# A change to a kernel

A Trainium2 kernel in raw Bass. Each change is traced through the code before it is run; then its result is given, and at the end why.

## The inputs

From the reference program:

~~~python
D_MODEL = 1024
BATCH = 1
SEQ = 256
DEPTH = 2
N_A = DEPTH // 2
N_B = DEPTH - N_A
CONV_WIDTH = 31
FFN_CONV_WIDTH = 3
D_FF = 2816
N_HEADS = 8
HEAD_DIM = D_MODEL // N_HEADS
WINDOWS = (128, 512, 2048)
DILATIONS = (1, 4, 16)
N_GROUPS = len(WINDOWS)
Q_WIDTH = N_GROUPS * N_HEADS * HEAD_DIM
BLOCK = 128
EPS = 1e-6
NEG_INF = -1e30
DEPTH_2 = 1
GRID_W = 64
CTX_LEN = 256
NH_M = 4
DQK_M = D_MODEL // 8
DV_M = D_MODEL // 4
MLSTM_CHUNK = 128
NH_D = 8
DH_D = D_MODEL // 16
Q_BLOCK = 128
ROPE_BASE = 10000.0
N_EXPERTS = 32
TOP_K = 4
D_FF_2 = D_MODEL
SWIGLU_LIMIT = 7.0
SWIGLU_ALPHA = 1.702
EXPERT_BLOCK = 128
NORM_EPS = 1e-6
SPLIT_SIZES = (NH_M * DQK_M, NH_M * DQK_M, NH_M * DV_M, 4 * NH_M, NH_M * DV_M,
               NH_D * 2 * DH_D, NH_D * 2 * DH_D, NH_D * 2 * DH_D, D_MODEL, D_MODEL)
IN_COLS = sum(SPLIT_SIZES)
_drawn_inputs = setup_inputs
def setup_inputs(seed=0):
    out = dict(first_inputs(seed))
    for name, value in second_inputs(seed + 1).items():
        if name != "x":
            out[name + "_2"] = value
    return out
def setup_inputs(seed=0):
    import zlib
    import numpy as np
    out = dict(_drawn_inputs(seed))
    spreads = {}
    factors = {'ffn_post_g': 3.363,
     'cm_b_in': 4.267,
     'cm_ln_b': 4.022,
     'kv_norm_g': 3.891,
     'ffn_dw_b': 4.194,
     'ctx_2': 2.962,
     'ada_b_2': 4.351,
     'norm1_g_2': 8.0,
     'norm2_g_2': 8.0,
     'mlstm_gate_b_2': 2.883,
     'mlstm_norm_g_2': 121.211,
     'diff_lambda_2': 8.0,
     'diff_norm_g_2': 40.819,
     'router_b_2': 36.247,
     'exp_b1_2': 38.282,
     'exp_b2_2': 200.0,
     'final_norm_g_2': 26.968}
    for name, (base, spread) in spreads.items():
        noise = np.random.default_rng([zlib.crc32(name.encode()), seed]).standard_normal(out[name].shape)
        drawn = base * np.exp(spread * noise) if base else spread * noise
        out[name] = jnp.asarray(drawn.astype(out[name].dtype))
    for name, factor in factors.items():
        out[name] = (out[name] * factor).astype(out[name].dtype)
    return out
~~~

## The kernel

This version passes the check below. Parts that the changes do not touch are left out, as marked.

~~~python
from contextlib import ExitStack
import numpy as np
import concourse.bass as bass
from concourse import mybir
P = 128
T = 256
D = 1024
KT = D // P
D_FF = 2816
FT = D_FF // P
TAPS = 31
GROUPS = 3
# ... lines 13 to 25 left out
WORK = 4
# ... lines 27 to 30 left out
SCALE_D = float(64 ** -0.5)
LAM_INIT = 0.8 - 0.6
# ... lines 33 to 37 left out
SCHEDULE = [
    ("cm_in", 8, 8), ("cm_out", 4, 4),
# ... lines 40 to 47 left out
FIRST_UNIT, SLABS_OF, UNITS_OF = {}, {}, {}
LOADS = []
_u = 0
for _n, _k, _w in SCHEDULE:
    FIRST_UNIT[_n], SLABS_OF[_n], UNITS_OF[_n] = _u, _k, _w
    _u += _w
    for _i in range(_k):
# ... lines 55 to 59 left out
        elif _n == "kv" and _i % 2:
            LOADS.append(("ada", _i // 2 + ADA_EARLY))
SLAB_AT = {_at: _g for _g, _at in enumerate(LOADS)}
DENSE_SLABS, UNITS = len(LOADS), _u
PARAMS = [("mix_pre", 16), ("mix_post", 16), ("ffn_pre", 16), ("ffn_post", 16), ("cm_b_in", 16),
          ("cm_dw", TAPS * 8), ("cm_dw_b", 8), ("cm_ln_g", 8), ("cm_ln_b", 8), ("cm_b_out", 8),
# ... lines 66 to 73 left out
CONSTS = [("ident", 128), ("ones", 128), ("mean1024", 128), ("mean256", 128), ("mean128", 128),
# ... lines 75 to 89 left out
def constants():
# ... lines 91 to 94 left out
    put("ident", (i == j) * 1.0)
# ... lines 96 to 127 left out
class Steps:
    def __init__(self, eng, sem):
        self.eng, self.sem, self.n, self.base = eng, sem, 0, 0
# ... lines 131 to 134 left out
    def ended(self, upto=None):
        self.eng.wait_ge(self.sem, self.base + (self.n if upto is None else upto))
    def __call__(self, ins):
        self.do(ins)
        self.ended()
def build(nc, d_x, d_ctx, d_par, d_con, d_mmask, d_rows, d_gatew, d_routerw, d_b1, d_b2, d_cond, d_dense, d_experts, d_out):
    ctx = ExitStack()
    with ctx:
# ... lines 143 to 145 left out
        for kind, count, stages in (
                ("sq", KT, norms + ["hm", "do", "n10", "n11"]), ("sum", 1, norms + ["n10", "n11"]),
                ("root", 1, norms + ["n10", "n11"]), ("x", KT, ["n1", "n3", "n6", "n8", "n11"]),
                ("h", KT, ["n0", "n2", "n4", "n5", "n7", "n11"]), ("h", KT, ["ln", "nc", "n9", "n10"]),
                ("p", KT, ["nc", "n9", "n10"]), ("tap", 2 * FT, ["ffn0", "ffn1"]), ("silu", FT, ["ffn0", "ffn1"]),
                ("act", FT, ["ffn0", "ffn1"]), ("out_slab", FT // 2, ["ffn0", "ffn1"])):
            for i, s in enumerate(stages):
                shared[f"{s}_{kind}"] = (f"{kind}_from_{stages[0]}_on", i * count)
        def before(name):
            return shared.get(name, (name, 0))[1]
        def sem(name):
            name = shared.get(name, (name, 0))[0]
            if name not in sems:
                sems[name] = ctx.enter_context(nc.semaphore(name))
            return sems[name]
        def sb(name, n, parts=P):
            return ctx.enter_context(nc.sbuf_tensor(name, [parts, n], F32))
# ... lines 163 to 167 left out
        rows = sb("rows", NROW)
        arena_n = 29400
        arena = sb("arena", arena_n)
        small = sb("small", 512)
        banks = [ctx.enter_context(nc.psum_tensor(f"bank{i}", [P, 512], F32)) for i in range(8)]
        def C(name, n=128, at=0):
            return con[:, CON[name] + at:CON[name] + at + n]
        def par_col(name, i):
            return par[:, PAR[name] + i:PAR[name] + i + 1]
        def area(at, n):
            assert at + n <= arena_n, (at, n)
            return arena[:, at:at + n]
        def tiles(ap, c):
            return ap.rearrange("p (c t) -> p c t", c=c)
        ident, ones = C("ident"), C("ones")
        H = tiles(area(0, 2048), KT)
        SQ = tiles(area(2048, 2048), KT)
        RS = area(4096, 512)
        TMP = area(4608, 1024)
        NB = 5632
        PADW = TAPS - 1 + T
# ... lines 189 to 196 stand in the diff
        F_ACT = tiles(area(NB + 1536, FT * T), FT)
        K_T = tiles(area(NB, 24 * T), 24)
        V_T = tiles(area(NB + 6144, 24 * T), 2)
        Q_T = tiles(area(NB + 12288, 24 * T), 24)
        MERGED = H
        A_S = [area(NB + 18432 + 1152 * i, 1152) for i in range(2)]
        A_P = [area(NB + 20736 + 1152 * i, 1152) for i in range(2)]
        A_PT = area(4096, 1152)
        A_SM = [area(NB + 23040 + 16 * i, 16) for i in range(2)]
        CSR = tiles(area(NB + 18432, 2048), 2)
        JUNK = tiles(area(NB + 20480, 3072), 3)
        UC = tiles(area(NB, 2048), KT)
        MQ = tiles(area(NB + 2048, 1024), 4)
        MK = tiles(area(NB + 3072, 2048), 4)
        MV = tiles(area(NB + 5120, 4096), 4)
        HM = tiles(area(NB + 9216, 2048), KT)
        DQ = tiles(area(NB + 11264, 2048), KT)
        DK = tiles(area(NB + 13312, 4096), KT)
        DV = tiles(area(NB + 17408, 4096), 4)
        DO = tiles(area(NB + 21504, 2048), KT)
        CT = DO
# ... lines 218 to 237 left out
        GL, LN, SGM = (tiles(area(NB + 5120 + 512 * i, 512), 2) for i in range(3))
# ... lines 239 to 250 left out
        SR = [area(MO + 64 + 64 * i, 64) for i in range(9)]
# ... lines 252 to 265 left out
        DMX, DNM, DDEN, DREC = ([small[:, 288 + 8 * i + 4 * b:292 + 8 * i + 4 * b] for b in range(2)] for i in range(4))
# ... lines 267 to 280 left out
        def unit_half(eng, u, halves):
            eng.wait_ge(sem(f"read{u % UNIT_BANKS}"), 2 * (u // UNIT_BANKS) + halves)
# ... lines 283 to 287 left out
        def units_read(eng, name):
            last = FIRST_UNIT[name] + UNITS_OF[name]
            for u in range(last - UNIT_BANKS, last):
                unit_half(eng, u, 2)
# ... lines 292 to 295 left out
        def slab_used(eng, g):
# ... lines 297 to 299 left out
            elif name == "gb":
                eng.wait_ge(sem("gb_done"), 2 * i + 2)
            elif UNITS_OF[name]:
                unit_ready(eng, FIRST_UNIT[name] + ((i + 1) * UNITS_OF[name] - 1) // SLABS_OF[name])
# ... lines 304 to 308 left out
        def passes(eng, body, first=None):
            with eng.Fori(0 if first is None else first, PAIRS) as p:
# ... lines 311 to 319 left out
        for i in range(2):
            second.append((FIRST_UNIT["mq"] + i, [MQ[:, 2 * i + j, :] for j in range(2)]))
        for name, to in (("mk", MK), ("mv", MV), ("dq", DQ), ("dk", DK), ("dv", DV)):
            for i in range(SLABS_OF[name]):
                if name == "dq":
                    second.append((FIRST_UNIT[name] + i, [to[:, 2 * i + j, :] for j in range(2)]))
                    continue
                for half in range(2):
# ... lines 328 to 331 left out
                    second.append((FIRST_UNIT[name] + 2 * i + half, dst))
# ... lines 333 to 336 left out
        def acc(c):
            return banks[WORK + c // 2][:, (c % 2) * T:(c % 2 + 1) * T]
        block = ctx.enter_context(nc.Block())
        @block.sync
        def _(sp):
            sp.dma_start(X, d_x).then_inc(sem("x_in"), 16)
            first = CON["upto"]
            sp.dma_start(con[:, 0:first], d_con[:, 0:first]).then_inc(sem("con_in"), 16)
            sp.dma_start(par[:, :], d_par).then_inc(sem("par_in"), 16)
            for g in range(DENSE_SLABS):
                if g == 2:
                    sp.dma_start(con[:, first:NCON], d_con[:, first:NCON]).then_inc(sem("tables_in"), 16)
# ... lines 349 to 370 left out
            for j in range(24):
                if j < RING:
                    slab_used(sp, DENSE_SLABS + j - RING)
                elif j < EXPERT_RING:
                    unit_ready(sp, FIRST_UNIT["wo"] + 3)
# ... lines 376 to 380 left out
            def body(n):
                p = n % PAIRS
                for j in range(24):
# ... lines 384 to 387 left out
                    src = d_experts[bass.ds(p * 24 + j, 1)].rearrange("o p n -> (o p) n")
                    sp.dma_start(expert_slab(j), src).then_inc(slot_sem(j), 16)
# ... lines 390 to 393 left out
        @block.tensor
        def _(pe):
            def product(u, g, src, token_major=False, wait_chunk=None):
                w = slab(g).rearrange("p (k n) -> p k n", k=KT)
                slab_loaded(pe, g)
                if u >= UNIT_BANKS:
                    unit_half(pe, u - UNIT_BANKS, 2)
                for j in range(2):
                    for k in range(KT):
# ... lines 403 to 405 left out
                        if token_major:
                            ins = nc.tensor.matmul(o, src[:, k, j * P:(j + 1) * P], w[:, k, :],
                                                   start=(k == 0), stop=(k == KT - 1))
                        else:
                            ins = nc.tensor.matmul(o, w[:, k, j * P:(j + 1) * P], src[:, k, :],
                                                   start=(k == 0), stop=(k == KT - 1))
                ins.then_inc(sem(f"unit{u % UNIT_BANKS}"), 1)
            def stage(name, src, ready=None, token_major=False, first=0, count=None):
                n = SLABS_OF[name] if count is None else count
                for i in range(first, first + n):
                    wait = (lambda k: pe.wait_ge(sem(ready), before(ready) + k + 1)) if ready and i == first else None
                    product(FIRST_UNIT[name] + i, SLAB_AT[name, i], src, token_major, wait)
# ... lines 418 to 422 left out
            def gate_half(n):
                name, i, j = ("go", "ga")[n // 8], n % 8 // 2, n % 2
                u, g = FIRST_UNIT[name] + i, SLAB_AT[name, i]
                if j == 0:
                    slab_loaded(pe, g)
                    unit_half(pe, u - UNIT_BANKS, 2)
# ... lines 429 to 437 left out
            def stat(name, half, mat, sq=SQ):
# ... lines 439 to 443 left out
            def ffn_out(layer):
                name = f"ffn{layer}_out"
                for i in range(SLABS_OF[name]):
# ... lines 447 to 449 left out
                    for kk in range(2):
                        k = 2 * i + kk
                        pe.wait_ge(sem(f"ffn{layer}_act"), before(f"ffn{layer}_act") + k + 1)
                        for m in range(KT):
                            ins = nc.tensor.matmul(
                                banks[WORK + m // 2][:, (m % 2) * T:(m % 2 + 1) * T],
# ... lines 456 to 458 left out
            def attention():
                def scores(h):
                    if h:
                        pe.wait_ge(sem("att_masked"), 4 * h)
                    for qt, keys, ats in ((1, 256, (0, 256, 512)), (0, 128, (768, 896, 1024))):
                        for g in range(GROUPS):
                            at = ats[g]
                            ins = nc.tensor.matmul(
                                banks[WORK + at // 512][:, at % 512:at % 512 + keys],
# ... lines 468 to 473 left out
                for h in range(HEADS):
                    if h + 1 < HEADS:
                        scores(h + 1)
                    for n in range(9):
# ... lines 478 to 482 left out
                            pe.wait_ge(sem("att_pt"), 3 * (h - 1) + n // 4 + 1)
                        ins = nc.tensor.transpose(banks[n // 4][:, (n % 4) * P:(n % 4 + 1) * P],
                                                  A_P[h % 2][:, n * P:(n + 1) * P], ident)
                        if n in (3, 7, 8):
                            ins.then_inc(sem("att_tr"), 1)
                    pe.wait_ge(sem("att_pt"), 3 * h + 3)
                    if h:
                        pe.wait_ge(sem("att_out"), h)
                    o = banks[7][:, 0:T]
                    for g in range(GROUPS):
                        v = V_T[:, 0, (g * HEADS + h) * P:(g * HEADS + h + 1) * P]
                        nc.tensor.matmul(o[:, 0:P], v, A_PT[:, (6 + g) * P:(7 + g) * P],
                                         start=(g == 0), stop=(g == 2), skip_group_check=True)
                    for g in range(GROUPS):
                        for kt in range(2):
                            v = V_T[:, kt, (g * HEADS + h) * P:(g * HEADS + h + 1) * P]
                            ins = nc.tensor.matmul(o[:, P:T], v, A_PT[:, (2 * g + kt) * P:(2 * g + kt + 1) * P],
                                                   start=(g == 0 and kt == 0), stop=(g == 2 and kt == 1),
                                                   skip_group_check=True)
                    ins.then_inc(sem("att_pv"), 1)
            mean = C("mean1024")
# ... lines 504 to 519 stand in the diff
            stage("cm_out", H, "ln_h")
            stat("n1", 0, mean)
            stat("n2", 1, mean)
            stage("ffn0_in", H, "n2_h")
            ffn_out(0)
            stat("n3", 0, mean)
            stat("n4", 1, mean)
            stage("kv", H, "n4_h", count=12)
            stage("kv", H, token_major=True, first=12, count=12)
            stage("q", SQ, "n5_h")
            attention()
            stage("o", MERGED, "att_out")
            stat("n6", 0, mean)
            stat("n7", 1, mean)
            stage("ffn1_in", H, "n7_h")
            ffn_out(1)
            stat("n8", 0, mean)
            stat("nc", 1, mean)
            pe.wait_ge(sem("nc_root"), before("nc_root") + 1)
            stat("n9", 0, mean)
            def two(name, token_major=False):
                for i in range(SLABS_OF[name]):
                    for half, (src, h) in enumerate(((UC, "nc_h"), (H, "n9_h"))):
                        pe.wait_ge(sem(h), before(h) + KT)
                        product(FIRST_UNIT[name] + 2 * i + half, SLAB_AT[name, i], src, token_major)
# ... lines 545 to 548 left out
            for t in range(4):
                src = (UC, H)[t // 2]
                for k in range(KT):
                    ins = nc.tensor.matmul(banks[4][:, 16 * t:16 * t + 16], src[:, k, (t % 2) * P:(t % 2 + 1) * P],
# ... lines 553 to 556 left out
            for d, (tri, order) in enumerate(((C("upto"), (0, 1, 2, 3)), (C("from_"), (1, 0, 3, 2)))):
                for n, t in enumerate(order):
# ... lines 559 to 565 left out
            for t in range(4):
                ins = nc.tensor.transpose(banks[6][0:8, t * P:(t + 1) * P], RR[:, t, :], ident)
# ... lines 568 to 580 left out
            for i in range(8):
                product(FIRST_UNIT["dv"] + i, SLAB_AT["dv", i // 2], (UC, H)[i % 2], True)
# ... lines 583 to 585 left out
            for h in range(4):
# ... lines 587 to 594 left out
                for d in range(2):
                    pick = ident[0:8, 4 * d + h:4 * d + h + 1].to_broadcast([8, P])
# ... lines 597 to 601 left out
                for kt in range(4):
                    for qt in range(2):
                        ins = nc.tensor.transpose(banks[6 + kt // 2][:, (kt % 2) * T + qt * P:(kt % 2) * T + (qt + 1) * P],
                                                  MP[:, qt, kt * P:(kt + 1) * P], ident)
# ... lines 606 to 635 left out
            for h in range(HEADS):
# ... lines 637 to 641 left out
                for kt in range(4):
                    for qt in range(2):
# ... lines 644 to 647 left out
                        ins = nc.tensor.transpose(banks[kt // 2][:, (kt % 2) * T + qt * P:(kt % 2) * T + (qt + 1) * P],
                                                  DP[h % 2][:, qt, kt * P:(kt + 1) * P], ident)
# ... lines 650 to 658 left out
            def do_stat(first, end):
                for h in range(first, end):
# ... lines 661 to 666 left out
            stage("wa", HM, "a_out", count=1)
            do_stat(6, 8)
            stage("wa", HM, first=1, count=3)
# ... lines 670 to 673 left out
            for t in range(2):
                for c in range(KT):
                    if t == 0:
                        pe.wait_ge(sem("n10_h"), before("n10_h") + c + 1)
                    ins = nc.tensor.transpose(banks[4 + 2 * t + c // 4][:, (c % 4) * P:(c % 4 + 1) * P],
                                              H[:, c, t * P:(t + 1) * P], ident)
# ... lines 680 to 690 left out
            nc.tensor.matmul(banks[1][:, 0:32], C("before"), M0, start=True, stop=True)
            nc.tensor.matmul(banks[1][:, 32:64], ones, M0, start=True, stop=False)
            nc.tensor.matmul(banks[1][:, 32:64], C("before"), M1, start=False, stop=True)
# ... lines 694 to 696 left out
            for t in range(2):
                ins = nc.tensor.transpose(banks[2][0:EXPERTS, t * P:(t + 1) * P], SR[1][:, 32 * t:32 * t + 32], ident)
# ... lines 699 to 727 left out
            def up(n, first, end):
                for i in range(first, end):
# ... lines 730 to 742 left out
            def hidden(n):
                for c in range(4):
                    pe.wait_ge(sem("act"), n * 4 + (c + 3))
                    for j in range(2):
                        ins = nc.tensor.transpose(banks[6 + c // 2][:, (c % 2 * 2 + j) * P:(c % 2 * 2 + j + 1) * P],
                                                  ACTS[:, c, j * P:(j + 1) * P], ident)
# ... lines 749 to 766 left out
            def body(n):
# ... lines 768 to 772 left out
                for t in range(2):
                    ins = nc.tensor.transpose(banks[4][:, t * P:(t + 1) * P], SELG[:, t, :], ident)
# ... lines 775 to 781 left out
            pe.sem_inc(sem("down"), 4)
            pe.sem_inc(sem("act_t"), 2)
            pe.wait_ge(sem("b1_in"), 16)
            pe.sem_inc(sem("selg_t"), 1)
# ... lines 786 to 792 left out
        @block.scalar
        def _(act):
            def square(name, src, ready=None, sq=SQ):
                for c in range(KT):
                    if ready:
                        act.wait_ge(sem(ready), before(ready) + c + 1)
                    nc.scalar.activation(sq[:, c, :], src(c), ACT.Square).then_inc(sem(name + "_sq"), 1)
            def root(name, half):
# ... lines 801 to 804 left out
                nc.scalar.activation(RS[:, half * T:(half + 1) * T], banks[STAT][:, half * T:(half + 1) * T],
                                     ACT.Sqrt, bias=EPS_COL).then_inc(sem(name + "_root"), 1)
            def ffn_in(layer):
                name = f"ffn{layer}_in"
                for j in range(FT + 1):
                    if j < FT:
                        u = FIRST_UNIT[name] + j
# ... lines 812 to 814 left out
                        for half, buf in ((0, F_CA), (1, F_CG)):
                            c = half * FT + j
                            nc.scalar.activation(buf[:, j % 2, :], half_of(u, half), ACT.Identity,
                                                 bias=par_col("ffn_dw_b", layer * 44 + c),
                                                 scale=par_col("ffn_dw", (layer * 3 + 2) * 44 + c))\
                              .then_inc(sem(f"ffn{layer}_tap"), 1)
                    if j >= 1:
                        unit_half(act, FIRST_UNIT[name] + j - 1, 2)
                        nc.scalar.activation(F_SG[:, (j - 1) % 2, :], F_CG[:, (j - 1) % 2, :],
                                             ACT.Silu).then_inc(sem(f"ffn{layer}_silu"), 1)
            def attention():
                def exps(h):
                    S, Pm, sm = A_S[h % 2], A_P[h % 2], A_SM[h % 2]
                    for i, (a, b) in enumerate(((0, 768), (768, 1152))):
                        act.wait_ge(sem("att_max"), 2 * h + i + 1)
                        if h >= 2 and i == 0:
                            act.wait_ge(sem("att_tr"), 3 * (h - 1))
                        nc.scalar.activation(Pm[:, a:b], S[:, a:b], ACT.Exp, bias=sm[:, 2 + i:3 + i],
                                             accum_out=sm[:, 4 + i:5 + i]).then_inc(sem("att_exp"), 1)
                exps(0)
                for h in range(HEADS):
                    for n in range(3):
                        act.wait_ge(sem("att_tr"), 3 * h + n + 1)
                        if h and n == 0:
                            act.wait_ge(sem("att_pv"), h)
                        w = 512 if n < 2 else 128
                        nc.scalar.copy(A_PT[:, n * 512:n * 512 + w], banks[n][:, 0:w])\
                          .then_inc(sem("att_pt"), 1)
                    if h + 1 < HEADS:
                        exps(h + 1)
                    act.wait_ge(sem("att_pv"), h + 1)
                    nc.scalar.copy(MERGED[:, h, :], banks[7][:, 0:T]).then_inc(sem("att_out"), 1)
            act.wait_ge(sem("eps_set"), 1)
            act.wait_ge(sem("x_in"), 16)
# ... lines 849 to 854 stand in the diff
                nc.scalar.activation(G[:, j, TAPS - 1:], half_of(u, 0), ACT.Identity,
# ... lines 856 to 864 stand in the diff
                act.wait_ge(sem("ln_scaled"), c + 1)
                nc.scalar.activation(H[:, c, :], U[:, c, :], ACT.Silu, bias=par_col("cm_ln_b", c),
                                     scale=par_col("cm_ln_g", c)).then_inc(sem("ln_h"), 1)
            act.wait_ge(sem("cond_in"), 16)
            for v in range(2):
                nc.scalar.activation(CSR[:, v, :], CSR[:, v, :], ACT.Silu).then_inc(sem("silu_c"), 1)
            for j in range(8):
                u = FIRST_UNIT["cm_out"] + j // 2
                unit_ready(act, u)
                nc.scalar.activation(SQ[:, j, :], half_of(u, j % 2), ACT.Square,
                                     bias=par_col("cm_b_out", j)).then_inc(sem("n1_sq"), 1)
                nc.scalar.activation(Y[:, j, :], half_of(u, j % 2), ACT.Identity,
                                     bias=par_col("cm_b_out", j)).then_inc(read_sem(u), 1)
            root("n1", 0)
            square("n2", lambda c: X[:, c, :], "n1_x")
            root("n2", 1)
            ffn_in(0)
            act.wait_ge(sem("ffn0_out_slab"), before("ffn0_out_slab") + 11)
            square("n3", acc)
            root("n3", 0)
            square("n4", lambda c: X[:, c, :], "n3_x")
            root("n4", 1)
            for i in range(0, 36, 2):
                u = FIRST_UNIT["kv"] + i
# ... lines 889 to 892 left out
            for j in range(8):
                u = FIRST_UNIT["o"] + j // 2
                unit_ready(act, u)
                nc.scalar.activation(SQ[:, j, :], half_of(u, j % 2), ACT.Square).then_inc(sem("n6_sq"), 1)
                nc.scalar.copy(Y[:, j, :], half_of(u, j % 2)).then_inc(read_sem(u), 1)
# ... lines 898 to 904 left out
            def shifted(name, v, m, dst):
                for c in range(KT):
                    act.wait_ge(sem(name + "_p"), before(name + "_p") + c + 1)
                    nc.scalar.activation(dst[:, c, :], dst[:, c, :], ACT.Identity, bias=MOD[:, m + c, v:v + 1])\
                      .then_inc(sem(name + "_h"), 1)
            def take(first, last):
                for i in range(first, last):
# ... lines 912 to 927 left out
            nc.scalar.activation(AB, AB, ACT.Exp, scale=-1.0).then_inc(sem("f_exp"), 1)
            act.wait_ge(sem("f_exp"), 1)
            nc.scalar.activation(AB, AB, ACT.Ln, bias=ONE_COL).then_inc(sem("f_ln"), 1)
            take(2, len(second))
            def raw_gate(n):
                name, i = ("go", "ga")[n // 4], n % 4
                u = FIRST_UNIT[name] + i
# ... lines 935 to 940 left out
            for h in range(4):
                act.wait_ge(sem("m_nm"), h + 1)
                for i in range(4):
                    nc.scalar.activation(ME[:, i, :], ME[:, i, :], ACT.Exp, bias=NM[:, i:i + 1]).then_inc(sem("m_exp"), 1)
# ... lines 945 to 955 left out
            def d_exps(h):
# ... lines 957 to 959 left out
                for i in range(4):
                    nc.scalar.activation(DP[h % 2][:, i, :], banks[4 + i][:, :], ACT.Exp, bias=DNM[h % 2][:, i:i + 1],
                                         scale=SCALE_D, accum_out=DDEN[h % 2][:, i:i + 1]).then_inc(sem("d_exp"), 1)
# ... lines 963 to 965 left out
            for b in range(2):
                nc.scalar.activation(RSM[:, 512 * b:512 * b + 512], banks[b][:, :], ACT.Sqrt, bias=EPS_COL)\
# ... lines 968 to 987 left out
            for b in range(4):
                act.wait_ge(sem("do_sum"), 1 if b < 3 else 2)
                nc.scalar.activation(RSD[:, 512 * b:512 * b + 512], banks[4 + b][:, :], ACT.Sqrt, bias=EPS_D,
                                     scale=(1.0 - LAM_INIT) ** -2).then_inc(sem("do_root"), 1)
            gate("ga", GA)
            gate("gb", GB)
            for c in range(KT):
                unit_half(act, FIRST_UNIT["wo"] + c // 2, c % 2 + 1)
                nc.scalar.activation(SQ[:, c, :], X[:, c, :], ACT.Square).then_inc(sem("n10_sq"), 1)
# ... lines 997 to 1001 left out
            for t in range(2):
                act.wait_ge(sem("top"), t + 1)
                nc.scalar.activation(SR[1][:, 32 * t:32 * t + 32], SR[2][:, 32 * t:32 * t + 32], ACT.Exp,
                                     bias=SR[5][:, 4 + t:5 + t]).then_inc(sem("gate_exp"), 1)
# ... lines 1006 to 1008 left out
                    nc.scalar.copy(XGT[:, 4 * b:4 * b + 4, :], tiles(banks[4 + b][:, :], 4)).then_inc(sem("xgt"), 1)
            def sigmoid(n, c):
                act.wait_ge(sem("up_read"), n * 8 + (2 * c + 5))
                act.wait_ge(sem("act"), n * 4 + (c + 1))
                nc.scalar.activation(SGM[:, c % 2, :], GL[:, c % 2, :], ACT.Sigmoid, scale=1.702).then_inc(sem("sig"), 1)
            def body(n):
                sigmoid(n, 0)
                sigmoid(n, 1)
                act.wait_ge(sem("selg_t"), n + 2)
                act.wait_ge(sem("scattered"), n * 4 + 4)
                nc.scalar.copy(SGT, banks[4][:, 0:256]).then_inc(sem("sgt"), 1)
                sigmoid(n, 2)
                sigmoid(n, 3)
                spread(n + 1)
                act.wait_ge(sem("down"), n * 4 + 4)
                for b in range(2):
                    act.wait_ge(sem("act_t"), n * 2 + (b + 3))
                    nc.scalar.copy(ACTT[:, 4 * b:4 * b + 4, :], tiles(banks[6 + b][:, :], 4)).then_inc(sem("act_out"), 1)
                act.wait_ge(sem("down"), n * 4 + 8)
                for b in range(2):
                    nc.scalar.copy(YE[:, 512 * b:512 * b + 512], banks[2 + b][:, :]).then_inc(sem("ye"), 1)
            spread(0)
# ... lines 1031 to 1036 stand in the diff
            V = nc.vector
            def rstd(name, half):
                dve.wait_ge(sem(name + "_root"), before(name + "_root") + 1)
                r = RS[:, half * T:(half + 1) * T]
                me(V.reciprocal(r, r))
                return r
            def normed(name, r, gain, dst=H):
                for c in range(KT):
                    V.scalar_tensor_tensor(dst[:, c, :], X[:, c, :], par_col(*gain(c)), r, ALU.mult,
                                           ALU.mult).then_inc(sem(name + "_h"), 1)
            def residual(name, r, y, gain):
                t = tiles(TMP, 4)
                for c in range(KT + 1):
                    if c < KT:
                        if c >= 4:
                            dve.wait_ge(sem(name + "_x"), before(name + "_x") + c - 3)
                        me.do(V.scalar_tensor_tensor(t[:, c % 4, :], y(c), par_col(*gain(c)), r, ALU.mult, ALU.mult))
                    if c:
                        me.ended(me.n - (c < KT))
                        V.tensor_tensor(X[:, c - 1, :], X[:, c - 1, :], t[:, (c - 1) % 4, :], ALU.add)\
                         .then_inc(sem(name + "_x"), 1)
            def ffn_in(layer):
                name = f"ffn{layer}_in"
                for j in range(FT + 1):
                    if j < FT:
                        u = FIRST_UNIT[name] + j
                        for back in (1, 2):
                            for half, buf in ((0, F_CA), (1, F_CG)):
                                if back == 1:
                                    dve.wait_ge(sem(f"ffn{layer}_tap"), before(f"ffn{layer}_tap") + 2 * j + 2)
                                else:
                                    me.ended(me.n - 1 + half)
                                c = half * FT + j
                                o = buf[:, j % 2, back:T]
                                ins = V.scalar_tensor_tensor(
                                    o, half_of(u, half)[:, 0:T - back],
                                    par_col("ffn_dw", (layer * 3 + 2 - back) * 44 + c), o, ALU.mult, ALU.add)
# ... lines 1074 to 1081 left out
            def attention():
                mask = C("mask", 1152)
                dve.wait_ge(sem("tables_in"), 16)
                def masked(h):
# ... lines 1086 to 1089 left out
                    for a, b in ((0, 512), (512, 768), (768, 1024), (1024, 1152)):
                        V.scalar_tensor_tensor(S[:, a:b], banks[WORK + a // 512][:, a % 512:a % 512 + b - a],
                                               SCALE_A, mask[:, a:b], ALU.mult, ALU.add)\
                         .then_inc(sem("att_masked"), 1)
                    for i, (a, b) in enumerate(((0, 768), (768, 1152))):
                        dve.wait_ge(sem("att_masked"), 4 * h + 2 * i + 2)
                        me.do(V.tensor_reduce(sm[:, i:i + 1], S[:, a:b], AX.X, ALU.max))
                    for i in range(2):
                        me.ended(me.n - 1 + i)
                        V.tensor_scalar(sm[:, 2 + i:3 + i], sm[:, i:i + 1], -1.0, None, ALU.mult)\
                         .then_inc(sem("att_max"), 1)
                def scaled(h):
                    Pm, sm = A_P[h % 2], A_SM[h % 2]
                    for i, (a, b) in enumerate(((0, 768), (768, 1152))):
                        dve.wait_ge(sem("att_exp"), 2 * h + i + 1)
                        me(V.reciprocal(sm[:, 6 + i:7 + i], sm[:, 4 + i:5 + i]))
                        V.tensor_scalar(Pm[:, a:b], Pm[:, a:b], sm[:, 6 + i:7 + i], None, ALU.mult)\
                         .then_inc(sem("att_p"), 1)
                masked(0)
                for h in range(HEADS):
                    scaled(h)
                    if h + 1 < HEADS:
                        masked(h + 1)
            def ada(first, end):
                for i in range(first, end):
                    slab_loaded(dve, SLAB_AT["ada", i])
                    w = tiles(slab(SLAB_AT["ada", i]), 2)
                    for j in range(2):
                        for v in range(2 if i < ADA_BOTH else 1):
                            n = ada_products(i) + (j * 2 + v if i < ADA_BOTH else j)
                            if n >= 3:
                                dve.wait_ge(sem("ada_done"), n - 2)
                            V.scalar_tensor_tensor(JUNK[:, n % 3, :], w[:, j, :], 1.0, CSR[:, v, :], ALU.mult, ALU.mult,
                                                   accum_out=MOD[:, 2 * i + j, v:v + 1]).then_inc(sem("ada_done"), 1)
# ... lines 1124 to 1158 stand in the diff
                 .then_inc(sem("ln_centred"), 1)
            r = rstd("ln", 1)
            for c in range(KT):
                V.tensor_tensor(U[:, c, :], U[:, c, :], r, ALU.mult).then_inc(sem("ln_scaled"), 1)
            units_read(dve, "cm_out")
            residual("n1", rstd("n1", 0), lambda c: Y[:, c, :], lambda c: ("mix_post", c))
            normed("n2", rstd("n2", 1), lambda c: ("ffn_pre", c))
            ffn_in(0)
            dve.wait_ge(sem("silu_c"), 2)
            ada(0, ADA_EARLY)
            residual("n3", rstd("n3", 0), acc, lambda c: ("ffn_post", c))
            r = rstd("n4", 1)
            normed("n4", r, lambda c: ("kv_norm", c))
            normed("n5", r, lambda c: ("mix_pre", 8 + c), SQ)
            for i in range(1, 36, 2):
                u = FIRST_UNIT["kv"] + i
                unit_ready(dve, u)
                for j in range(2):
                    V.tensor_copy(kvq(i, j), half_of(u, j)).then_inc(read_sem(u), 1)
                n = ADA_EARLY + i // 2
                if n < ADA_SLABS:
# ... lines 1180 to 1182 left out
            residual("n6", rstd("n6", 0), lambda c: Y[:, c, :], lambda c: ("mix_post", 8 + c))
# ... lines 1184 to 1186 left out
            for v in range(2):
                me(V.tensor_tensor(MOD[:, 0:16, v], MOD[:, 0:16, v], par[:, PAR["ada_b"]:PAR["ada_b"] + 16], ALU.add))
                me(V.scalar_tensor_tensor(GS1[:, :, v], MOD[:, 8:16, v], 1.0, par[:, PAR["norm1"]:PAR["norm1"] + 8],
                                          ALU.add, ALU.mult))
# ... lines 1191 to 1193 left out
            V.tensor_reduce(LAM[:, 0:2], tiles(LW, 2), AX.X, ALU.add).then_inc(sem("lam_dot"), 1)
            residual("n8", rstd("n8", 0), acc, lambda c: ("ffn_post", 8 + c))
            def modulated(name, r, src, gain, dst):
                for c in range(KT):
                    V.scalar_tensor_tensor(dst[:, c, :], src[:, c, :], gain(c), r, ALU.mult, ALU.mult)\
                     .then_inc(sem(name + "_p"), 1)
            def take(first, last):
                for i in range(first, last):
# ... lines 1202 to 1210 left out
            me(V.tensor_scalar(LAM[:, 5:6], LAM[:, 4:5], -1.0, -LAM_INIT, ALU.mult, ALU.add))
            take(0, 2)
            dve.wait_ge(sem("gates"), 1)
            me(V.tensor_tensor(GT, tiles(banks[4][:, 0:64], 4),
                               rows[:, 256:272].unsqueeze(1).to_broadcast([P, 4, 16]), ALU.add))
# ... lines 1216 to 1237 left out
            for i in range(8):
                take(26 + i, 27 + i)
                r = i // 4
                for c in (2 * (i % 4), 2 * (i % 4) + 1):
# ... lines 1242 to 1248 left out
                    V.tensor_tensor(x, x, t, ALU.add).then_inc(sem("rope"), 1)
            dve.wait_ge(sem("mmask_in"), 16)
            four = lambda a: a.rearrange("p (q d) -> p q d", q=2)
            for h in range(4):
# ... lines 1253 to 1255 left out
                for i in range(4):
                    me.do(V.tensor_tensor(ME[:, i, :], banks[6 + i % 2][:, :], MMASK[:, i, :], ALU.add))
                for i in range(4):
                    me.ended(me.n - 3)
                    me.do(V.tensor_reduce(MX[:, i:i + 1], ME[:, i, :], AX.X, ALU.max))
                me.ended()
# ... lines 1262 to 1267 left out
                me.ended()
# ... lines 1269 to 1276 left out
                for q in range(2):
                    me.ended(me.n - 1 + q)
                    V.scalar_tensor_tensor(MP[:, q, :], ME[:, 2 * q + 1, :], REC[:, 2 * q + 1:2 * q + 2], MP[:, q, :],
                                           ALU.mult, ALU.add).then_inc(sem("m_p"), 1)
            def d_max(h):
# ... lines 1282 to 1285 left out
                me.ended()
# ... lines 1287 to 1291 left out
            def out_normed(c):
                dve.wait_ge(sem("hm_r"), c // 2 + 1)
                V.scalar_tensor_tensor(HM[:, c, :], HM[:, c, :], par_col("m_norm", c), RSM[:, (c // 2) * T:(c // 2 + 1) * T],
                                       ALU.mult, ALU.mult).then_inc(sem("hm_normed"), 1)
            d_max(0)
            for h in range(HEADS):
# ... lines 1298 to 1303 left out
                for q in range(2):
                    me.ended(me.n - 1 + q)
                    V.scalar_tensor_tensor(DP[b][:, q, :], DP[b][:, 2 + q, :], DREC[b][:, 2 + q:3 + q], DP[b][:, q, :],
                                           ALU.mult, ALU.add).then_inc(sem("d_a"), 1)
# ... lines 1308 to 1311 left out
                elif h < 7:
                    for c in range(3 * (h - 4), min(3 * (h - 3), KT)):
                        out_normed(c)
            me(V.tensor_tensor(MOD[:, 16:48, 0], MOD[:, 16:48, 0], par[:, PAR["ada_b"] + 16:PAR["ada_b"] + 48], ALU.add))
            me(V.scalar_tensor_tensor(GS2, MOD[:, 32:40, 0], 1.0, par[:, PAR["norm2"]:PAR["norm2"] + 8], ALU.add, ALU.mult))
# ... lines 1317 to 1320 left out
            def gated_a(c):
                u = FIRST_UNIT["wa"] + c // 2
# ... lines 1323 to 1332 left out
            for c in range(KT):
                me.ended(me.n - 3 + c // 2)
                V.scalar_tensor_tensor(DO[:, c, :], DO[:, c, :], par_col("d_norm", c), RSD[:, c * T:(c + 1) * T],
# ... lines 1336 to 1340 left out
            for c in range(KT):
                u = FIRST_UNIT["wb"] + c // 2
# ... lines 1343 to 1347 left out
                unit_half(dve, u, c % 2 + 1)
                V.tensor_tensor(YM[:, c, :], YM[:, c, :], t[:, c % 4, :], ALU.add).then_inc(sem("ym"), 1)
            for c in range(KT):
                u = FIRST_UNIT["wo"] + c // 2
                unit_ready(dve, u)
                V.scalar_tensor_tensor(X[:, c, :], half_of(u, c % 2), MOD[:, 16 + c, 0:1], X[:, c, :], ALU.mult, ALU.add)\
# ... lines 1354 to 1360 left out
            me(V.tensor_tensor(tiles(SR[2], 2), tiles(banks[0][:, 0:64], 2),
                               rows[:, 272:304].unsqueeze(1).to_broadcast([P, 2, EXPERTS]), ALU.add))
            for t in range(2):
# ... lines 1364 to 1369 left out
                me(V.tensor_reduce(SR[5][:, t:t + 1], SR[4][:, at], AX.X, ALU.add))
                me.do(V.tensor_scalar(SR[5][:, 2 + t:3 + t], SR[5][:, t:t + 1], -1.0, float(TOP_K), ALU.mult, ALU.add))
                me(V.tensor_tensor_scan(SR[7][:, at], SR[3][:, 32:64], SR[6][:, at], 0.0, ALU.mult, ALU.add))
                me(V.scalar_tensor_tensor(SR[8][:, at], SR[7][:, at], SR[5][:, 2 + t:3 + t], SR[6][:, at],
                                          ALU.is_le, ALU.mult))
                V.tensor_tensor(SR[0][:, at], SR[4][:, at], SR[8][:, at], ALU.add).then_inc(sem("chosen"), 1)
# ... lines 1376 to 1388 left out
            me(V.scalar_tensor_tensor(SR[5][:, 18:19], full, 2.0 * CAP, SR[5][:, 17:18], ALU.is_gt, ALU.add))
            V.scalar_tensor_tensor(NEXT, full, 3.0 * CAP, SR[5][:, 18:19], ALU.is_gt, ALU.add).then_inc(sem("extra"), 1)
            for t in range(2):
                me.do(V.scalar_tensor_tensor(SR[8][:, 32 * t:32 * t + 32], banks[1][:, 32 * t:32 * t + 32], 1.0,
                                             SR[0][:, 32 * t:32 * t + 32], ALU.add, ALU.mult))
            me.ended()
            for r in range(4):
                me.do(V.tensor_scalar(POSA[:, :, 32 * r:32 * r + 32], tiles(SR[8], 2), -1.0 - CAP * r, None, ALU.add))
# ... lines 1397 to 1401 left out
            me.ended()
# ... lines 1403 to 1411 left out
            def one_hot(p):
                for e in range(2):
                    V.tensor_copy(ONEH[:, e * CAP:(e + 1) * CAP], ident[0:EXPERTS, bass.ds(p * 2 + e, 1)]
# ... lines 1415 to 1423 left out
            dve.sem_inc(sem("up_read"), 4)
            dve.sem_inc(sem("act"), 2)
            dve.sem_inc(sem("scat_read"), 2)
            dve.sem_inc(sem("moe_steps"), 1)
# ... lines 1428 to 1430 left out
            def add_scattered(n):
                dve.wait_ge(sem("scat_read"), n * 4 + 2)
                for j in range(4):
                    dve.wait_ge(sem("scattered"), n * 4 + (j + 1))
                    V.tensor_tensor(YACC[:, 2 * j:2 * j + 2, :], YACC[:, 2 * j:2 * j + 2, :],
                                    tiles(banks[6 + j % 2][:, :], 2), ALU.add).then_inc(sem("scat_read"), 1)
            def body(n):
                moe.n, moe.base = 0, n * MOE_STEPS + 1
                dve.wait_ge(sem("sel"), n + 1)
                moe.ended(0)
                moe.do(V.tensor_copy(POSC, POSA[:, :, bass.ds(n * 2, 4)]))
                moe.do(V.tensor_copy(GATC, GATA[:, :, bass.ds(n * 2, 2)]))
                moe.ended()
# ... lines 1444 to 1447 left out
                for c in range(4):
                    glu, lin, sig = GL[:, c % 2, :], LN[:, c % 2, :], SGM[:, c % 2, :]
# ... lines 1450 to 1452 left out
                    V.tensor_scalar(tiles(glu, 2), bank[:, :, 0, :], 7.0, None, ALU.min).then_inc(sem("up_read"), 1)
# ... lines 1454 to 1456 left out
                    moe(V.scalar_tensor_tensor(lin, lin, 1.0, glu, ALU.add, ALU.mult))
# ... lines 1458 to 1470 left out
            for c in range(KT):
                V.scalar_tensor_tensor(X[:, c, :], YACC[:, c, :], MOD[:, 40 + c, 0:1], X[:, c, :], ALU.mult, ALU.add)\
# ... lines 1473 to 1479 left out
def kernel(**inputs):
# ... lines 1481 to 1486 left out
    weights = {
        "ada": a["ada_w_2"][0].T.reshape(ADA_SLABS, 2, P, D).transpose(0, 2, 1, 3).reshape(ADA_SLABS, P, SLAB),
        "cm_in": slabs(a["cm_w_in"][0], 2), "cm_out": slabs(a["cm_w_out"][0]),
# ... lines 1490 to 1504 left out
    par = np.concatenate([columns(v) for v in (
        a["mix_pre_g"], a["mix_post_g"], a["ffn_pre_g"], a["ffn_post_g"], a["cm_b_in"], a["cm_dw"], a["cm_dw_b"],
# ... lines 1507 to 1528 left out
~~~

## The check

Each version is built for the chip and then run in the instruction-level simulator with its race detector on. The run must end, and the outputs must be finite and agree with the reference within bounds. A version can fail by a data race, a semaphore race, a deadlock, NaN or inf, wrong values, a read of memory that it has not written, or a refusal by the build. The simulator fills memory that was never written with NaN and refuses most reads of bytes that still belong to an earlier tile.

## Change 1, to the kernel above

~~~diff
--- before.py
+++ after.py
@@ -189,8 +189,19 @@
         G = tiles(area(NB, KT * PADW), KT)
         U = tiles(area(NB + 2304, 2048), KT)
         SG = tiles(area(NB + 15000, 2048), KT)
-        DIAG = tiles(area(NB + 7000, 2 * TAPS * P), 2 * TAPS)
+        DIAG = tiles(area(NB + 7000, TAPS * P), TAPS)
         Y = tiles(area(NB + 4864, 2048), KT)
+        PROD = SQ
+        U6 = Y[:, 6, :]
+        POOL_TAPS = [(2, k) for k in range(10)]
+        for k in range(TAPS):
+            POOL_TAPS += [(2, k + 10)] * (k + 10 < TAPS) + [(3, k)]
+        POOL_TAPS += [(6, k) for k in range(16)]
+        TAPS_AFTER = [0, 0, 10, 20, 30, 40, 50, 60, len(POOL_TAPS)]
+        def first_tap(n):
+            return POOL_TAPS[n][1] == 0
+        def pool_acc(c):
+            return U6 if c == 6 else U[:, c, :]
         F_CA = tiles(area(NB, 512), 2)
         F_CG = tiles(area(NB + 512, 512), 2)
         F_SG = tiles(area(NB + 1024, 512), 2)
@@ -504,16 +515,15 @@
             pe.wait_ge(sem("con_in"), 16)
             stat("n0", 0, mean)
             stage("cm_in", H, "n0_h")
-            for c in (6, 7):
-                pe.wait_ge(sem("glu"), c + 1)
-                for k in range(TAPS):
-                    n = (c - 6) * TAPS + k
-                    pe.wait_ge(sem("diag"), n + 1)
-                    ins = nc.tensor.matmul(banks[WORK + 1][:, (c - 6) * T:(c - 5) * T], DIAG[:, n, :], G[:, c, k:k + T],
-                                           start=(k == 0), stop=(k == TAPS - 1))
+            pe.wait_ge(sem("glu"), KT)
+            for k in range(TAPS):
+                pe.wait_ge(sem("diag"), k + 1)
+                ins = nc.tensor.matmul(banks[WORK + 1][:, 0:T], DIAG[:, k, :], G[:, 7, k:k + T],
+                                       start=(k == 0), stop=(k == TAPS - 1))
             ins.then_inc(sem("conv_pe"), 1)
-            for c in range(KT):
-                pe.wait_ge(sem("conv"), c + 1)
+            for c, done, count in ((0, "conv", 1), (1, "conv", 2), (2, "conv_pool", 1), (3, "conv_pool", 2),
+                                   (4, "conv", 3), (5, "conv", 4), (6, "conv", 5), (7, "conv", 6)):
+                pe.wait_ge(sem(done), count)
                 ins = nc.tensor.matmul(banks[WORK][:, 0:T], mean, U[:, c, :], start=(c == 0), stop=(c == KT - 1))
             ins.then_inc(sem("ln_mean"), 1)
             stat("ln", 1, mean)
@@ -849,6 +859,23 @@
             square("n0", lambda c: X[:, c, :])
             root("n0", 0)
             act.wait_ge(sem("par_in"), 16)
+            for k in range(TAPS):
+                nc.scalar.activation(DIAG[:, k, :], ident, ACT.Copy, scale=par_col("cm_dw", k * 8 + 7)).then_inc(sem("diag"), 1)
+            def taps(first, end):
+                for n in range(first, end):
+                    c, k = POOL_TAPS[n]
+                    if k == 0:
+                        act.wait_ge(sem("glu"), c + 1)
+                    w, src = par_col("cm_dw", k * 8 + c), G[:, c, k:k + T]
+                    if k == 0 and c < 6:
+                        nc.scalar.activation(pool_acc(c), src, ACT.Identity, bias=par_col("cm_dw_b", c), scale=w)\
+                            .then_inc(sem("tap"), 1)
+                    elif k == 0:
+                        nc.scalar.activation(pool_acc(c), src, ACT.Copy, scale=w).then_inc(sem("tap"), 1)
+                    else:
+                        if n >= KT:
+                            act.wait_ge(sem("summed"), n - KT + 1)
+                        nc.scalar.activation(PROD[:, n % KT, :], src, ACT.Copy, scale=w).then_inc(sem("tap"), 1)
             for j in range(8):
                 u = FIRST_UNIT["cm_in"] + j
                 unit_ready(act, u)
@@ -856,9 +883,8 @@
                                      bias=par_col("cm_b_in", j)).then_inc(read_sem(u), 1)
                 nc.scalar.activation(SG[:, j, :], half_of(u, 1), ACT.Sigmoid,
                                      bias=par_col("cm_b_in", 8 + j)).then_inc(read_sem(u), 1)
-                for n in range(8 * j, min(8 * j + 8, 2 * TAPS)):
-                    nc.scalar.activation(DIAG[:, n, :], ident, ACT.Copy,
-                                         scale=par_col("cm_dw", n % TAPS * 8 + 6 + n // TAPS)).then_inc(sem("diag"), 1)
+                taps(TAPS_AFTER[j - 1] if j else 0, TAPS_AFTER[j])
+            taps(TAPS_AFTER[7], TAPS_AFTER[8])
             square("ln", lambda c: U[:, c, :], "ln_centred")
             root("ln", 1)
             for c in range(KT):
@@ -1031,6 +1057,29 @@
             passes(act, body)
             square("n11", lambda c: X[:, c, :], "n11_x")
             root("n11", 0)
+        @block.gpsimd
+        def _(pool):
+            def sums(first, end):
+                for n in range(first, end):
+                    c, k = POOL_TAPS[n]
+                    pool.wait_ge(sem("tap"), n + 1)
+                    last = [i for i in range(n) if POOL_TAPS[i][0] == c]
+                    if first_tap(n):
+                        pool.sem_inc(sem("summed"), 1)
+                        continue
+                    if not first_tap(last[-1]):
+                        pool.wait_ge(sem("summed"), last[-1] + 1)
+                    ins = nc.gpsimd.tensor_tensor(pool_acc(c), pool_acc(c), PROD[:, n % KT, :], ALU.add)
+                    ins.then_inc(sem("summed"), 1)
+                    if k == TAPS - 1:
+                        pool.wait_ge(sem("summed"), n + 1)
+                        pool.sem_inc(sem("conv_pool"), 1)
+            pool.wait_ge(sem("pads"), 1)
+            for j in range(8):
+                unit_half(pool, FIRST_UNIT["cm_in"] + j, 2)
+                nc.gpsimd.tensor_tensor(G[:, j, TAPS - 1:], G[:, j, TAPS - 1:], SG[:, j, :], ALU.mult).then_inc(sem("glu"), 1)
+                sums(TAPS_AFTER[j - 1] if j else 0, TAPS_AFTER[j])
+            sums(TAPS_AFTER[7], TAPS_AFTER[8])
         @block.vector
         def _(dve):
             me = Steps(dve, sem("dve_steps"))
@@ -1124,35 +1173,37 @@
             me(V.memset(ONE_COL, 1.0))
             me(V.memset(EPS_D, EPS / (1.0 - LAM_INIT) ** 2))
             V.memset(EPS_COL, EPS).then_inc(sem("eps_set"), 1)
-            me(V.memset(G[:, :, 0:TAPS - 1], 0.0))
+            V.memset(G[:, :, 0:TAPS - 1], 0.0).then_inc(sem("pads"), 1)
             dve.wait_ge(sem("x_in"), 16)
             dve.wait_ge(sem("par_in"), 16)
             dve.wait_ge(sem("con_in"), 16)
             normed("n0", rstd("n0", 0), lambda c: ("mix_pre", c))
-            def conv(c):
-                for k in range(TAPS):
-                    for i in range(2):
+            def conv(c, first=0, width=2):
+                for k in range(first, TAPS):
+                    for i in range(width):
                         w, src = par_col("cm_dw", k * 8 + c + i), G[:, c + i, k:k + T]
-                        if k == 0:
+                        if k == first:
                             me.do(V.tensor_scalar(U[:, c + i, :], src, w, par_col("cm_dw_b", c + i),
                                                   ALU.mult, ALU.add))
                             continue
-                        me.ended(me.n - 1 if k < TAPS - 1 else me.n - 1 + i)
+                        me.ended(me.n - width + 1 if k < TAPS - 1 else me.n - width + 1 + i)
                         ins = V.scalar_tensor_tensor(U[:, c + i, :], src, w, U[:, c + i, :], ALU.mult, ALU.add)
-                        if k < TAPS - 1:
+                        if k < TAPS - 1 or width == 1:
                             me.do(ins)
                         else:
                             ins.then_inc(sem("conv"), 1)
-            for j in range(8):
-                unit_half(dve, FIRST_UNIT["cm_in"] + j, 2)
-                V.tensor_tensor(G[:, j, TAPS - 1:], G[:, j, TAPS - 1:], SG[:, j, :], ALU.mult).then_inc(sem("glu"), 1)
-                if j in (1, 3, 7):
-                    dve.wait_ge(sem("glu"), j + 1)
-                    conv(min(j - 1, 4))
+            dve.wait_ge(sem("glu"), 2)
+            conv(0)
+            dve.wait_ge(sem("glu"), 6)
+            conv(4)
+            dve.wait_ge(sem("glu"), 7)
+            conv(6, 16, 1)
+            me.ended()
+            dve.wait_ge(sem("summed"), len(POOL_TAPS))
+            V.tensor_tensor(U[:, 6, :], U[:, 6, :], U6, ALU.add).then_inc(sem("conv"), 1)
             dve.wait_ge(sem("conv_pe"), 1)
-            for c in (6, 7):
-                V.tensor_scalar(U[:, c, :], banks[WORK + 1][:, (c - 6) * T:(c - 5) * T], par_col("cm_dw_b", c), None,
-                                ALU.add).then_inc(sem("conv"), 1)
+            V.tensor_scalar(U[:, 7, :], banks[WORK + 1][:, 0:T], par_col("cm_dw_b", 7), None, ALU.add)\
+             .then_inc(sem("conv"), 1)
             dve.wait_ge(sem("ln_mean"), 1)
             for c in range(KT):
                 V.tensor_tensor(U[:, c, :], U[:, c, :], banks[WORK][:, 0:T], ALU.subtract)\
~~~

### Trace

1. The diff in order.
 - Layout: `DIAG` shrinks to 31 blocks. `PROD` aliases `SQ` and `U6` aliases `Y[:, 6, :]`. `POOL_TAPS` and `TAPS_AFTER` are new.
 - PE: only chunk 7 is convolved through `DIAG`, into bank WORK+1. The mean matmuls wait on `conv` and `conv_pool`.
 - ACT: all `diag` writes move ahead of the `cm_in` loop. `taps` writes `U`, `U6` and `PROD`, and increments `tap`.
 - Pool: a new block does the GLU products (`glu`) and the sums (`summed`, `conv_pool`), after `pads`.
 - DVE: the pad memset signals `pads`. The GLU leaves this engine, and `conv` takes `first` and `width`.

2. Layout, relative to NB: G is 0..2288, U 2304..4352, U6 6400..6656, DIAG 7000..10968 and SG 15000..17048. These are disjoint. PROD is arena 2048..4096, below H's users in NB and above H, which ends at 2048. The arena does not grow.

3. Is `SQ` still being read when PROD is written? `stat("n0")` reads it, and `root("n0", 0)` on ACT reads that stat's bank. The wait of `root` itself is among the left-out lines. Beyond it, the taps follow `unit_ready` on `cm_in` units, which PE issues after its `stat`. At the other end, `square("ln")` needs `ln_centred`, then `ln_mean`, then `conv` 5, which follows `summed` 78. Both ends are ordered.

4. DIAG reads `ident`. ACT waits for `par_in` here. PE waited for `con_in` before `stat("n0")`, and ACT's root uses that result. Each of the 31 writes increments `diag`, and PE waits for k+1. PE waits `glu` 8 for G[7]. The column weight is `k * 8 + 7`, which is right for chunk 7.

5. Tap list. Indices 0..9 are (2,0..9). Then 10=(2,10), 11=(3,0), 12=(2,11), 13=(3,1), and so on to 51=(3,20), 52=(3,21) and 61=(3,30). (2,30) is at 50. Indices 62..77 are (6,0..15), so the length is 78. Every kernel tap of chunks 2 and 3 appears once. Chunk 6 has 0..15 here and 16..30 in `conv(6, 16, 1)`. Its bias comes once, from DVE's `tensor_scalar`, since ACT's `k == 0` path with c = 6 uses Copy. The values are complete.

6. Can ACT and Pool block each other? At j=2 ACT has read both halves, then waits `glu` 3. Pool posts `glu` 3 before `sums(0, 10)`. ACT's n=9 waits `summed` 2, which Pool reaches inside the same call. At j=3, n=11 waits `glu` 4, which is posted first. The tail 60..78 needs `glu` 7 while 8 is posted. No cycle appears.

7. Pads. Pool waits `pads` 1 before the first `glu`, and ACT's and PE's reads follow `glu`. DVE wrote the pads itself and then waits `glu` 2. The GLU reads SG after `unit_half(..., 2)`, whose two increments ride on the ACT writes of G and SG. All Pool operands are fp32 SBUF, which is legal for it.

8. DVE `conv`. With width 2, `me.n - 1` is the old value. With width 1, each step waits `me.n`, its predecessor. The last step uses `me.do`, followed by `me.ended()`. `conv` receives 1,2 (chunks 0,1), 3,4 (4,5), 5 (6) and 6 (7), matching PE's table. `conv_pool` 1 and 2 are chunks 2 and 3, each after Pool waits `summed` n+1.

9. `summed` carries two kinds of increment: `ins.then_inc(sem("summed"), 1)` on a Pool tensor_tensor, and `pool.sem_inc(sem("summed"), 1)` for a first tap. Does n=0 matter? Nothing from `summed` is in flight, so the value is 1. n=1 has only a first tap behind it and makes 2. n=2 waits 2, and so on. n=10 waits 10 and is issued.

10. n=11 is (3,0). Pool waits `tap` 12 and then does `sem_inc`. Does anything make this wait for tensor_tensor 10? ACT's tap 11 has k == 0, so it waits only `glu` 4. ACT's tap 10 waited `summed` 3. Neither implies that sum 10 finished. The Trainium skill's PSUM page states that semaphore operations are sequencer instructions, and that the sequencer waits only for earlier instructions to be dispatched, not completed. So `summed` can become 11 with sum 10 still running.

11. Who waits for 11? n=12, (2,11), has `last[-1]` = 10 and executes `pool.wait_ge(sem("summed"), 11)`. It intends the completion of sum 10, but the `sem_inc` of n=11 can satisfy it. It then reads and writes `U[:, 2, :]`, the tensor sum 10 is updating.

12. ACT at n=18 waits `summed` 18-8+1 = 11, then overwrites `PROD[:, 2, :]`, the slot sum 10 reads. The same early increment opens that wait. With ACT ahead of Pool and held at this ring limit, the condition is plausible in ordinary timing.

13. Is the other mid-stream first tap exposed? n=62 follows n=61, k=30, where Pool executes `wait_ge(summed, 62)`. That one is ordered. Likewise `conv_pool` increments have their own wait. Only n=11 lacks one.

14. Later waits such as n=14 needing 13: the count then covers 0..12, and Pool's queue is strict FIFO, so increments from engine instructions arrive in order. The trouble is confined to value 11.

15. Weighing. Layout, taps, bias and liveness hold. The wait for `summed` 11 can be met by either of two increments that nothing orders, and it guards both U[2] and PROD[2]. A race detector is expected to name the semaphore itself first, ahead of the memory accesses behind it. The remaining doubt is whether the detector treats a Pool `sem_inc` as ordered after the preceding engine increment. The forecast is a semaphore race.

Verdict before the run: it fails with a semaphore race (chance of passing: 27 in 100).

### Result

The version failed with a semaphore race.

~~~text
SemaphoreRace: Activation (I-6069) waits for semaphore $212 summed >= 11, which can be met by Pool (I-7445) (incremented it to 11) and also by Pool (I-7447) (incremented it to 12): on hardware the wait may pass after either.
~~~

## Trying a fix

Steps 10 to 12 found this. Pool (I-7445), the increment to 11, is tensor sum 10; Pool (I-7447), to 12, is the n=11 `sem_inc`; Activation (I-6069) is tap 18's wait for 11. The first-tap branch must wait for `summed` n before its increment.

~~~diff
--- before.py
+++ after.py
@@ -1066,4 +1066,6 @@
                     last = [i for i in range(n) if POOL_TAPS[i][0] == c]
                     if first_tap(n):
+                        if n:
+                            pool.wait_ge(sem("summed"), n)
                         pool.sem_inc(sem("summed"), 1)
                         continue
~~~

At n=11 Pool now waits for 11, reached only when sum 10 ends, before posting 12. Sum 12 and tap 18 are then safe. At n=62 the wait repeats one already made. Nothing later is needed to reach either count, so no deadlock arises. The remaining doubt is the interleaved sums 12 and 13 onward, two in flight with ordinary increments; DVE's counted pairs use the same pattern and passed. A pass is likely. Chance of passing: 80 in 100.

The patched version passed the check.

The run confirms that the wait before the first-tap increment closes the race; the patched version was not run on a chip. The patch cures the fault. It gives up next to nothing: sum 12 waits for 11 anyway, and at n=62 Pool has just waited for 62, so that wait adds no order. At n=0 no sum has been issued, so skipping the wait is safe.

## Why change 1 failed

For a wait for at least a count, an increment that it did not count is safe when it is ordered after the wait, or after the increments that it counted. The first-tap increment at n=11 was ordered after neither. The Trainium skill's PSUM page gives the mechanism named in step 10.

Before the change there was no `summed` and no product ring: DVE convolved chunks 2 and 3 itself and held each step after the first tap by `me.ended`. On a chip, ACT could overwrite a product still being read.

The trace in hindsight. The forecast was right. Steps 10 and 12 decided it. Step 11 names a second waiter on 11, Pool at n=12, which the message does not mention; the patched version protects it as well. Step 3 rested partly on the left-out wait in `root`. The doubt in step 15, whether a Pool `sem_inc` counts as ordered after an earlier Pool engine increment, is settled: the checker does not treat it so unless a wait that covers that increment or an explicit drain stands between them.

To carry over. When a change lets a queue raise one semaphore both by bare `sem_inc` and by engine completions, check for each wait on it that every bare increment the wait does not count is ordered after the wait, or after the increments that the wait counts. A wait for the preceding engine increment, placed before the bare one, gives the second order.
